# Transformer block with modulation, differential attention, MLP and two gated attention layers

A Trainium2 kernel in raw Bass, and a series of changes to it. Each change is traced through the code, then its result is given.

The kernel takes 256 tokens of width 2048 through one modulated block with differential attention and an MLP, then two gated attention layers and a final norm. SP streams weight units into four `raw` slots, and PE multiplies operands split into a rounded part and a remainder, accumulating in the PSUM tensor `acc`. Gated attention runs in rounds: PE writes scores to `turn`, DVE masks them into `sm`, ACT exponentiates, PE transposes the probabilities through bank 0 of `aux`, ACT copies them to `pT`, and PE accumulates the output in bank 1 of `aux`. Every engine runs its own stream with loops over blocks, heads or key groups, and many tensors share memory. Only semaphores order the engines, with awaited values computed from round, pair and loop index by `plus`.

## The inputs

The reference program's inputs, by name, type and shape:

~~~text
x: float32 [1, 256, 2048]
c: float32 [1, 2048]
ctx: float32 [1, 256, 2048]
c_ctx: float32 [2048]
w_mod: float32 [1, 2048, 12288]
b_mod: float32 [1, 12288]
norm_attn_w: float32 [1, 2048]
w_in: float32 [1, 2048, 8192]
q_norm_w: float32 [1, 64]
k_norm_w: float32 [1, 64]
lambda_q1: float32 [1, 64]
lambda_k1: float32 [1, 64]
lambda_q2: float32 [1, 64]
lambda_k2: float32 [1, 64]
subln_w: float32 [1, 128]
pool_w: float32 [1, 4, 256, 256]
pool_scale: float32 [1, 1024]
w_a_up: float32 [1, 1024, 2048]
w_b_up: float32 [1, 1024, 2048]
w_o: float32 [1, 2048, 2048]
norm_mlp_w: float32 [1, 2048]
w_ff1: float32 [1, 2048, 8192]
w_ff2: float32 [1, 8192, 2048]
positions_2: int32 [1, 256]
norm_w_2: float32 [2, 2048]
final_norm_w_2: float32 [2048]
a_w_in_2: float32 [1, 2048, 4608]
a_sinks_2: float32 [1, 32]
a_w_out_2: float32 [1, 2048, 2048]
b_w_in_2: float32 [1, 2048, 5728]
b_cmp_k_pos_2: float32 [1, 32, 64]
b_cmp_k_w1_2: float32 [1, 2048, 256]
b_cmp_k_w2_2: float32 [1, 256, 64]
b_cmp_v_pos_2: float32 [1, 32, 64]
b_cmp_v_w1_2: float32 [1, 2048, 256]
b_cmp_v_w2_2: float32 [1, 256, 64]
b_w_out_2: float32 [1, 2048, 2048]
c_w_in_2: float32 [0, 2048, 8192]
c_conv_w_2: float32 [0, 3, 2048]
c_w_out_2: float32 [0, 2048, 2048]
~~~

## The kernel

This version passes the check below. Parts that the changes do not touch are left out, as marked.

~~~python
from contextlib import ExitStack
import concourse.bass as bass
import concourse.mybir as mybir
import numpy as np
F32, F32R, I32 = mybir.dt.float32, mybir.dt.float32r, mybir.dt.int32
ACT = mybir.ActivationFunctionType
ALU = mybir.AluOpType
AX = mybir.AxisListType
P = 128
D = 2048
KT = D // P
NW = 512
UK = 4
L = 256
T = L // P
HEADS1, VD = 8, 128
W1 = 1024
EPS1, EPS2 = 1e-6, 1e-5
LAM_INIT = 0.8 - 0.6
HD = 64
KVG = 4
HG = 8
NC = 15
NEG = -1.0e30
B_GATES = 96
ROT = 8
PHASES = [("mod1", 32, 8), ("ctx", 16, 4), ("in", 64, 16), ("up", 16, 8), ("mod2", 64, 16), ("wo", 16, 4),
          ("mlp", 128, 48), ("a_in", 36, 9), ("a_out", 16, 4), ("b_att", 32, 8), ("b_z", 16, 4),
          ("b_out", 16, 4)]
UNIT, GROUP = {}, {}
UNITS = _g = 0
# ... lines 32 to 34 left out
BUILDS = [("ctx", 8), ("x", 8), ("pool", 4), ("heads", 4), ("mix", 8), ("mlp", 8), ("hidden", 32),
          ("a", 8), ("a_o", 8), ("b", 8), ("b_o", 8)]
BUILD = {}
# ... lines 38 to 41 left out
RMS = {"rows": 0, "att1": 4, "mlp": 28, "a": 29, "b": 30, "final": 31}
ROUND_A, ROUND_B = 0, 8
V_NORM1, V_NORM2, V_NORM_A, V_NORM_B, V_POOL, V_SUBLN, V_KPOS, V_VPOS, V_END = 0, 16, 32, 48, 64, 72, 73, 89, 105
def plus(base, step, i):
    return base if i is None else base + step * i
def dit_kernel(nc, a, out):
    ctx = ExitStack()
    sb = lambda n, s, d=F32: ctx.enter_context(nc.sbuf_tensor(n, s, d))
    sem = lambda n: ctx.enter_context(nc.semaphore(n))
# ... lines 51 to 56 left out
    with nc.sbuf_tensor("hhi", [P, 8, L], F32R) as hhi, nc.sbuf_tensor("hlo", [P, 8, L], F32R) as hlo:
# ... lines 58 to 112 left out
    sm = v3(qkv[:, 6144:8192], L)
    pT = v3(qkv[:, 8192:9216], NW)
    kTs = qkv[0:HD, 9216:10240]
    kTw = z2[0:HD, 0, 0:1024]
    kdup = z2[:, 0, 1024:2048].rearrange("p (t g n) -> p t g n", t=T, g=KVG)
    kcT = z2[:, 1, 0:1024]
    cmpv = z2[0:NC, 1, 0:256]
    blkT = z2[:, 1, 1024:1984].rearrange("p (l g c) -> p l g c", l=16, g=KVG)
    w1c = v3(rows, 256)
    w2c = qkv[:, 8192:8448].rearrange("p (w k n) -> p w k n", w=2, k=2)
    hx, hy, hz = sm[0:60, 0, :], sm[0:60, 1, :], sm[0:60, 2, :]
    hT = v3(qkv[:, 6144 + 768:6144 + 888], 60)
    rope_t = [qkv[:, 6144 + 512 * n:6144 + 512 * (n + 1)] for n in range(4)]
    causal, windowed = tab[:, 0:384], tab[:, 384:640]
    cmp_mask, cmp_any = tab[:, 640:670], tab[:, 670:672]
    otmp = z2[:, 1, 512:1024]
    fin_w = big[:, 0:2048]
    acc = ctx.enter_context(nc.psum_tensor("acc", [P, 4, NW], F32))
    turn = ctx.enter_context(nc.psum_tensor("turn", [P, 2, NW], F32))
    aux = ctx.enter_context(nc.psum_tensor("aux", [P, 2, NW], F32))
    aux_flat = aux[:, :, :].rearrange("p b n -> p (b n)")
    turn_flat = turn[:, :, :].rearrange("p b n -> p (b n)")
    raw_in = [sem(f"raw_in{i}") for i in range(4)]
    hi_ready, lo_ready = sem("hi_ready"), sem("lo_ready")
    units_used = sem("units_used")
    acc_freed = sem("acc_freed")
    turned = sem("turned")
    hi_rounded, xt_ready = sem("hi_rounded"), sem("xt_ready")
    act_chain, dve_chain = sem("act_chain"), sem("dve_chain")
    params_in, setup_turned, cols_ready = sem("params_in"), sem("setup_turned"), sem("cols_ready")
    silu_exp, modw_ready = sem("silu_exp"), sem("modw_ready")
# ... lines 144 to 150 left out
    pool_in, pooled, pooled_copied = sem("pool_in"), sem("pooled"), sem("pooled_copied")
    slab_ready, slab_turned, slabT_ready = sem("slab_ready"), sem("slab_turned"), sem("slabT_ready")
    scores1, max1, exp1, attn1 = sem("scores1"), sem("max1"), sem("exp1"), sem("attn1")
    attn_turned, attnT_ready, head_out, head_done = sem("attn_turned"), sem("attnT_ready"), sem("head_out"), sem("head_done")
    head_sq = sem("head_sq")
    mixed, x_in, squared, res_done, norm_done = sem("mixed"), sem("x_in"), sem("squared"), sem("res_done"), sem("norm_done")
    masks_in, roped, kT_turned, kT_ready = sem("masks_in"), sem("roped"), sem("kT_turned"), sem("kT_ready")
    qs_ready, q_turned, qT_ready = sem("qs_ready"), sem("q_turned"), sem("qT_ready")
    scores2, masked2, max2, exp2, sink_arg, sink_exp = (sem(n) for n in ("scores2", "masked2", "max2", "exp2", "sink_arg", "sink_exp"))
    probs_turned, probsT_ready, out2, out2_taken = (sem(n) for n in ("probs_turned", "probsT_ready", "out2", "out2_taken"))
    cmp_w_in, dup_ready, cmp_turned, cmp_copied, blk_ready, hid_ready = (sem(n) for n in (
        "cmp_w_in", "dup_ready", "cmp_turned", "cmp_copied", "blk_ready", "hid_ready"))
    gelu_x, gelu_arg, gelu_tanh, gelu_done, hT_turned, hT_ready, cmp_out, cmp_stored = (sem(n) for n in (
        "gelu_x", "gelu_arg", "gelu_tanh", "gelu_done", "hT_turned", "hT_ready", "cmp_out", "cmp_stored"))
    gates_done, gated, fin_in, out_sent = sem("gates_done"), sem("gated"), sem("fin_in"), sem("out_sent")
    def apart(eng, signal, value, passed):
        eng.wait_ge(signal, value)
        eng.sem_inc(passed, 1)
    def chained(eng, signal):
        count = [0, 0]
        def link(ins, i=None):
            count[0] += 1
            ins.then_inc(signal, 1)
            eng.wait_ge(signal, plus(count[0], count[1], i))
        def looped(per, turns):
            count[1] = per
            start = count[0]
            def end():
                assert count[0] - start == per, (count[0] - start, per)
                count[0], count[1] = start + per * turns, 0
            return end
        return link, looped
    block = ctx.enter_context(nc.Block())
    @block.sync
    def _(sp):
        def load(u, src, i=None, per=0):
            if not (u < 4 and i is None):
                sp.wait_ge(lo_ready, plus(u - 3, per, i))
            sp.dma_start(raw[:, u % 4], src.rearrange("(k p) n -> p k n", p=P)).then_inc(raw_in[u % 4], 16)
        def column_blocks(name, w, first, blocks, c0=0, k_units=4, skip=0):
            with sp.Fori(0, blocks) as j:
                for k in range(k_units):
                    load(UNIT[name] + first + k, w[k * 512:(k + 1) * 512, bass.ds(c0 + j * NW, NW)], j, k_units)
        for k in range(4):
            load(k, a["w_mod"][k * 512:(k + 1) * 512, 0:NW])
        with sp.Fori(1, 8) as j:
            for k in range(4):
                sp.wait_ge(lo_ready, 4 * j + (k - 3))
                sp.dma_start(raw[:, k], a["w_mod"][k * 512:(k + 1) * 512, bass.ds(j * NW, NW)]
                             .rearrange("(k p) n -> p k n", p=P)).then_inc(raw_in[k], 16)
        column_blocks("ctx", a["w_in"], 0, 4, c0=W1)
        column_blocks("in", a["w_in"], 0, 16)
        with sp.Fori(0, 4) as j:
            for n, w in enumerate((a["w_a_up"], a["w_b_up"])):
                for k in range(2):
                    load(UNIT["up"] + 2 * n + k, w[k * 512:(k + 1) * 512, bass.ds(j * NW, NW)], j, 4)
        column_blocks("mod2", a["w_mod"], 0, 16, c0=2 * D)
        column_blocks("wo", a["w_o"], 0, 4)
        with sp.Fori(0, 8) as e:
            for n in range(2):
                for k in range(4):
                    load(UNIT["mlp"] + 4 * n + k,
                         a["w_ff1"][k * 512:(k + 1) * 512, bass.ds(e * W1 + n * NW, NW)], e, 16)
            for n in range(4):
                for k in range(2):
                    load(UNIT["mlp"] + 8 + 2 * n + k,
                         a["w_ff2"][bass.ds(e * W1 + k * 512, 512), n * NW:(n + 1) * NW], e, 16)
        column_blocks("a_in", a["a_w_in"], 0, 9)
        column_blocks("a_out", a["a_w_out"], 0, 4)
        column_blocks("b_att", a["b_w_in"], 0, 8)
        column_blocks("b_z", a["b_w_in"], 0, 4, c0=D + 6 * KVG * HD + B_GATES)
        column_blocks("b_out", a["b_w_out"], 0, 4)
        sp.wait_ge(norm_done, 1)
        sp.dma_start(out.rearrange("(t p) n -> p t n", p=P), rows3).then_inc(out_sent, 16)
        sp.wait_ge(out_sent, 16)
    @block.gpsimd
    def _(pool):
        pool.memset(neghalf[:, :], -0.5).then_inc(half_set, 1)
        small = [
            (ident[:, :], a["c_ident"]), (sel[:, :], a["c_sel"]),
            (vec1[0:96, :], a["b_mod"].rearrange("(r n) -> r n", n=P)),
            (vec1[96:112, :], a["c"].rearrange("(r n) -> r n", n=P)),
            (vec1[112:128, :], a["c_ctx"].rearrange("(r n) -> r n", n=P)),
            (vec2[V_NORM1:V_NORM2, :], a["norm_attn_w"].rearrange("(r n) -> r n", n=P)),
            (vec2[V_NORM2:V_NORM_A, :], a["norm_mlp_w"].rearrange("(r n) -> r n", n=P)),
            (vec2[V_NORM_A:V_POOL, :], a["norm_w"].rearrange("l (r n) -> (l r) n", n=P)),
            (vec2[V_POOL:V_SUBLN, :], a["pool_scale"].rearrange("(r n) -> r n", n=P)),
            (vec2[V_SUBLN:V_KPOS, :], a["subln_w"].rearrange("(r n) -> r n", n=P)),
            (vec2[V_KPOS:V_VPOS, :], a["kpos"].rearrange("(l two) d -> l (two d)", two=2)),
            (vec2[V_VPOS:V_END, :], a["vpos"].rearrange("(l two) d -> l (two d)", two=2)),
            (rows3, a["ctx"].rearrange("(t p) n -> p t n", p=P)),
            (res3, a["x"].rearrange("(t p) n -> p t n", p=P)),
            (qkw[:, 0, :], a["q_norm_w"].partition_broadcast(P)), (qkw[:, 1, :], a["k_norm_w"].partition_broadcast(P)),
            (rcos, a["c_cos"]), (rsin, a["c_sin"]), (invf[:, 0, :], a["c_invf"]),
            (pos2[:, :], a["positions"].rearrange("(t p) -> p t", p=P)),
            (sinks[:, :], a["sinks"].partition_broadcast(P)),
        ] + [(lamv[:, n, :], a[f"lam{n}"].partition_broadcast(P)) for n in range(4)]
        assert len(small) == 25
        for dst, src in small:
            slow = {"allow_slow_non_contiguous": True} if dst.dtype == I32 else {}
            pool.dma_start(dst, src, **slow).then_inc(params_in, 16)
        pool.wait_ge(half_set, 1)
        def root(n, width, i=None, per=0):
            pool.wait_ge(mean_ready, plus(n + 1, per, i))
            pool.tensor_tensor(rstd[:, 0:width], mean[:, 0:width], neghalf[:, 0:width], ALU.pow).then_inc(rstd_ready, 1)
        with pool.Fori(0, 4) as i:
            root(RMS["rows"], 1, i, 1)
        pool.wait_ge(turned, BUILD["x"])
        pool.dma_start(band, a["c_band"]).then_inc(pool_in, 16)
        pool.dma_start(poolw, a["pool_w"].rearrange("g (c p) n -> p g c n", p=P)).then_inc(pool_in, 16)
        with pool.Fori(0, HEADS1) as h:
            root(RMS["att1"], 12, h, 3)
            for t in range(T):
                root(RMS["att1"] + 1 + t, 1, h, 3)
        pool.wait_ge(turned, BUILD["mix"])
        pool.dma_start(tab[:, 0:672], a["c_masks"]).then_inc(masks_in, 16)
        pool.wait_ge(acc_freed, GROUP["mod2"])
        pool.dma_start(ga_b, a["b_mod"][2 * D:3 * D].partition_broadcast(P)).then_inc(bias_in, 16)
        pool.dma_start(gm_b, a["b_mod"][5 * D:6 * D].partition_broadcast(P)).then_inc(bias_in, 16)
        pool.dma_start(res3, a["x"].rearrange("(t p) n -> p t n", p=P)).then_inc(x_in, 16)
        root(RMS["mlp"], 2)
        root(RMS["a"], 2)
        root(RMS["b"], 2)
        pool.wait_ge(turned, BUILD["b"] + 8)
        for n, (w1, w2) in enumerate((("kw1", "kw2"), ("vw1", "vw2"))):
            if n:
                pool.wait_ge(hid_ready, n)
            else:
                pool.wait_ge(out2, 4 * ROUND_B)
            pool.dma_start(w1c, a[w1].rearrange("(k p) n -> p k n", p=P)).then_inc(cmp_w_in, 16)
            pool.dma_start(w2c[:, n], a[w2].rearrange("(k p) n -> p k n", p=P)).then_inc(cmp_w_in, 16)
        pool.wait_ge(acc_freed, GROUP["b_z"] + 1)
        pool.dma_start(fin_w, a["final_norm_w"].partition_broadcast(P)).then_inc(fin_in, 16)
        root(RMS["final"], 2)
    @block.scalar
    def _(act):
# ... lines 287 to 294 left out
        def group_done(last, i=None, per=0):
            act.wait_ge(units_used, plus(last + 1, per, i))
        def banks(g):
            return acc[:, 2 * (g % 2):2 * (g % 2) + 2, :]
        def build(g, k, dst, scale=None, shift=None, i=None, per=0):
            bank = turn[:, g % 2, :]
            act.wait_ge(turned, plus(g + 1, per, i))
            out2 = dst[:, k:k + 2, :].rearrange("p k n -> p (k n)")
            if scale is None:
                act.activation(out2, bank, ACT.Copy).then_inc(hi_rounded, 1)
            elif shift is None:
                for n in range(2):
                    ins = act.activation(dst[:, k + n, :], bank[:, n * L:(n + 1) * L], ACT.Copy, scale=scale(k + n))
                ins.then_inc(hi_rounded, 1)
            else:
                if g % 8 >= 2:
                    act.wait_ge(xt_ready, g - 1)
                for n in range(2):
                    ins = act.activation(mtmp[:, g % 2, n * L:(n + 1) * L], bank[:, n * L:(n + 1) * L],
                                         ACT.Identity, scale=scale(k + n), bias=shift(k + n))
                link(ins)
                act.activation(out2, mtmp[:, g % 2, :], ACT.Copy).then_inc(hi_rounded, 1)
        act.wait_ge(setup_turned, 1)
        act.activation(cols1[:, :], aux[:, 0, 0:P], ACT.Copy)
# ... lines 319 to 328 left out
        with act.Fori(0, 4) as i:
            act.activation(junk, arena[:, bass.ds(i * D, D)], ACT.Square, accum_out=lam[:, 6:7]).then_inc(sumsq_ready, 1)
            for n in range(2):
                split(u0 + 4 * n + 2, 4, i, 8)
                if n == 0:
                    act.wait_ge(modcol_ready, i)
                group_done(u0 + 4 * n + 3, i, 8)
                act.activation(modrow[0:4, n, :], acc[0:4, 2 * n, :], ACT.Copy).then_inc(acc_freed, 1)
# ... lines 337 to 366 left out
        with act.Fori(0, HEADS1) as h:
            act.wait_ge(slab_turned, h + 1)
            act.activation(slabT, aux_flat[:, 0:768], ACT.Copy).then_inc(slabT_ready, 1)
            for t in range(T):
# ... lines 371 to 384 left out
        with act.Fori(0, 8) as i:
            for n in range(2):
                split(u0 + 4 * n + 2, 4, i, 8)
                if n == 0:
                    act.wait_ge(modcol_taken, plus(4, 1, i))
                group_done(u0 + 4 * n + 3, i, 8)
                act.activation(modrow[0:4, n, :], acc[0:4, 2 * n, :], ACT.Copy).then_inc(acc_freed, 1)
# ... lines 392 to 419 left out
        with act.Fori(0, 2) as i:
            for n in range(2):
                split(u0 + 20 + 4 * n + 2, 4, i, 8)
                group_done(u0 + 20 + 4 * n + 3, i, 8)
                act.activation(z2[:, :, bass.ds(i * W1 + n * NW, NW)], banks(1 + n), ACT.Silu).then_inc(acc_freed, 1)
        def turn_keys(n, dst):
            act.wait_ge(kT_turned, n + 1)
            act.activation(dst, turn_flat[0:HD, :], ACT.Copy).then_inc(kT_ready, 1)
        def queries(n, g, per):
            act.wait_ge(q_turned, plus(4 * n, 4, g))
            act.activation(qs, q2[:, :, bass.ds(g * NW, NW)], ACT.Copy).then_inc(qs_ready, 1)
            for b in range(4):
                act.wait_ge(q_turned, plus(4 * n + b + 1, 4, g))
                act.activation(qT[:, 2 * b:2 * b + 2].rearrange("p h t n -> p (h t n)"), turn[0:HD, b % 2, :], ACT.Copy)\
                   .then_inc(qT_ready, 1)
        def attend(r, g, per, keys, sink=False):
            act.wait_ge(max2, plus(r + 1, per, g))
            for p in range(4):
                for h in (2 * p, 2 * p + 1):
                    ins = act.activation(sm[:, h, 0:keys], sm[:, h, 0:keys], ACT.Exp, bias=m8[:, h:h + 1],
                                         accum_out=s8[:, h:h + 1])
                ins.then_inc(exp2, 1)
            if sink:
                act.wait_ge(sink_arg, plus(r + 1, per, g))
                act.activation(lam[:, :], lam[:, :], ACT.Exp).then_inc(sink_exp, 1)
            for p in range(4):
                act.wait_ge(probs_turned, plus(4 * r + p + 1, 4 * per, g))
                if p >= 1:
                    act.wait_ge(out2, plus(4 * r + p - 1, 4 * per, g))
                else:
                    act.wait_ge(out2, plus(4 * r, 4 * per, g))
                kt = -(-keys // P)
                rows_ = min(keys, P)
                act.activation(pT[0:rows_, p % 2, 0:2 * kt * P], aux[0:rows_, 0, 0:2 * kt * P], ACT.Copy)\
                   .then_inc(probsT_ready, 1)
        turn_keys(0, kTs)
        with act.Fori(0, KVG) as g:
# ... lines 457 to 479 left out
        for n in range(2):
# ... lines 481 to 489 left out
            if n == 0:
                act.activation(cmpk[:, :], aux[0:HD, 0, 0:60], ACT.Copy).then_inc(cmp_stored, 1)
            else:
                act.activation(cmpv, aux[0:NC, 0, 0:256], ACT.Copy).then_inc(cmp_stored, 1)
        turn_keys(1, kTs)
        turn_keys(2, kTw)
# ... lines 496 to 501 left out
        with act.Fori(0, 2) as i:
            for n in range(2):
                split(u0 + 4 * n + 2, 4, i, 8)
                group_done(u0 + 4 * n + 3, i, 8)
                act.activation(z2[:, :, bass.ds(i * W1 + n * NW, NW)], banks(g0 + n), ACT.Silu).then_inc(acc_freed, 1)
        for g in range(8):
            build(BUILD["b_o"] + g, 2 * g, xhi)
# ... lines 509 to 512 left out
    def _(dve):
# ... lines 514 to 525 left out
        def build(g, k, hi, lo, scale=None, shift=False, i=None, per=0):
            dve.wait_ge(hi_rounded, plus(g + 1, per, i))
            bank = turn[:, g % 2, :]
            flat = lambda x: x[:, k:k + 2, :].rearrange("p k n -> p (k n)")
            if shift:
                dve.tensor_tensor(flat(lo), mtmp[:, g % 2, :], flat(hi).bitcast(F32), ALU.subtract).then_inc(xt_ready, 1)
            elif scale is None:
                dve.tensor_tensor(flat(lo), bank, flat(hi).bitcast(F32), ALU.subtract).then_inc(xt_ready, 1)
            else:
                for n in range(2):
                    ins = dve.scalar_tensor_tensor(lo[:, k + n, :], bank[:, n * L:(n + 1) * L], scale(k + n),
                                                   hi[:, k + n, :].bitcast(F32), ALU.mult, ALU.subtract)
                ins.then_inc(xt_ready, 1)
        def left_operand_of_conditions():
            link(dve.memset(xhi[:, :, 0:P].bitcast(F32), 0.0))
# ... lines 541 to 543 left out
        def rms_rows(n, eps, dst, src, width):
            for t in range(T):
                ins = dve.tensor_tensor_reduce(out=dst[:, t], in0=src[:, t], in1=src[:, t], scale=1.0, scalar=0.0,
                                               op0=ALU.mult, op1=ALU.add, accum_out=mean[:, t:t + 1])
            link(ins)
            dve.tensor_scalar(mean[:, 0:T], mean[:, 0:T], 1.0 / width, eps, ALU.mult, ALU.add).then_inc(mean_ready, 1)
            dve.wait_ge(rstd_ready, n + 1)
            for t in range(T):
                ins = dve.tensor_scalar(dst[:, t], src[:, t], rstd[:, t:t + 1], None, ALU.mult)
            return ins
# ... lines 554 to 556 left out
        for n in range(2):
            ins = dve.tensor_tensor_reduce(out=junk[:, 0:HD], in0=lamv[:, 2 * n, :], in1=lamv[:, 2 * n + 1, :], scale=1.0,
                                           scalar=0.0, op0=ALU.mult, op1=ALU.add, accum_out=lam[:, n:n + 1])
            link(ins) if n == 0 else ins.then_inc(lam_sum, 1)
        dve.wait_ge(lam_done, 1)
        link(dve.tensor_tensor(lam[:, 4:5], lam[:, 2:3], lam[:, 3:4], ALU.subtract))
# ... lines 563 to 587 left out
        with dve.Fori(0, 4) as i:
# ... lines 589 to 596 left out
            split(u0 + 8, 2, i, 8)
            dve.wait_ge(modcol_ready, i + 1)
            dve.tensor_copy(modcol[:, bass.ds(i * 16, 16)], aux[:, 1, 0:16]).then_inc(modcol_taken, 1)
            end()
        mc = modcol[:, :].rearrange("p (s c) -> p c s", c=2)
        dve.wait_ge(modcol_taken, 4)
        for c, (sc, sh) in enumerate(((scale_x, shift_x), (scale_ctx, shift_ctx))):
            link(dve.tensor_tensor(sc[:, :], mc[:, c, 16:32], cols1[:, 16:32], ALU.add))
# ... lines 605 to 619 left out
        with dve.Fori(0, HEADS1) as h:
# ... lines 621 to 626 left out
            link(dve.tensor_tensor(slab3.rearrange("p s (c d) -> p s c d", c=2), src.rearrange("p s (c d) -> p s c d", c=2),
                                   bc(rstd[:, 0:12].rearrange("p (s c) -> p s c", c=2).unsqueeze(3), [P, 6, 2, HD]), ALU.mult), h)
            dve.wait_ge(slab_turned, h)
            dve.tensor_tensor(slab.rearrange("p s (c d) -> p s c d", c=2), slab3.rearrange("p s (c d) -> p s c d", c=2),
                              bc(cosw.unsqueeze(2), [P, 6, 2, HD]), ALU.mult)
# ... lines 632 to 674 left out
        def broadcast(dst, first, n0):
            with dve.Fori(0, 2) as i:
                for n in range(2):
                    split(u0 + first + 4 * n + 2, 4, i, 8)
                dve.wait_ge(modcol_ready, plus(n0 + 1, 1, i))
                part = dst[:, bass.ds(i * W1, W1)]
                dve.tensor_tensor(part, aux_flat, part, ALU.add).then_inc(modcol_taken, 1)
        broadcast(ga_b, 0, 4)
        with dve.Fori(0, 4) as i:
            for n in range(2):
                split(u0 + 16 + 4 * n + 2, 4, i, 8)
            dve.wait_ge(modcol_ready, plus(7, 1, i))
            dve.tensor_copy(modcol[:, bass.ds(i * 16, 16)], aux[:, 1, 0:16]).then_inc(modcol_taken, 1)
        broadcast(gm_b, 48, 10)
        link(dve.tensor_tensor(scale_x[:, :], mc[:, 0, 16:32], cols1[:, 64:80], ALU.add))
# ... lines 690 to 693 left out
        dve.wait_ge(x_in, 16)
        u0, g0 = UNIT["wo"], GROUP["wo"]
        with dve.Fori(0, 2) as i:
            end = looped(2, 2)
            for n in range(2):
                split(u0 + 4 * n + 2, 4, i, 8)
                group_done(u0 + 4 * n + 3, i, 8)
                cols = bass.ds(i * W1 + n * NW, NW)
                link(dve.tensor_tensor(mtmp, banks(n), bc(ga_b[:, cols].unsqueeze(1), [P, T, NW]), ALU.mult), i)
                dve.tensor_tensor(res3[:, :, cols], res3[:, :, cols], mtmp, ALU.add).then_inc(acc_freed, 1)
            end()
        dve.wait_ge(acc_freed, GROUP["mlp"])
        rms_rows(RMS["mlp"], EPS1, rows3, res3, D).then_inc(normed, 1)
        for g in range(8):
            build(BUILD["mlp"] + g, 2 * g, xhi, xlo, shift=True)
        dve.wait_ge(xt_ready, BUILD["hidden"])
        link(dve.memset(yacc, 0.0))
        u0, g0 = UNIT["mlp"], GROUP["mlp"]
        with dve.Fori(0, 8) as e:
            for n in range(2):
                split(u0 + 4 * n + 2, 4, e, 16)
                dve.wait_ge(acc_freed, plus(g0 + n + 1, 6, e))
                part = hid[:, :, n * NW:(n + 1) * NW]
                dve.tensor_tensor(part, part, part, ALU.mult).then_inc(squared, 1)
            for g in range(4):
                build(BUILD["hidden"] + g, 2 * g, hhi, hlo, i=e, per=4)
            for n in range(4):
                split(u0 + 10 + 2 * n, 2, e, 16)
                group_done(u0 + 9 + 2 * n, e, 16)
                part = yacc[:, :, n * NW:(n + 1) * NW]
                dve.tensor_tensor(part, banks(n), part, ALU.add).then_inc(acc_freed, 1)
# ... lines 725 to 733 left out
        def rotate(x, n_heads):
            x1, x2 = x[:, :, :, 0:ROT], x[:, :, :, ROT:2 * ROT]
            shape = [P, T, n_heads, ROT]
            cos, sin = (bc(w[:, :, :].unsqueeze(2), shape) for w in (ropc, rops))
            tmp = [r[:, 0:T * n_heads * ROT].rearrange("p (t h d) -> p t h d", t=T, d=ROT) for r in rope_t]
            for dst, src, w in ((tmp[0], x1, cos), (tmp[1], x2, sin), (tmp[2], x2, cos), (tmp[3], x1, sin)):
                ins = dve.tensor_tensor(dst, src, w, ALU.mult)
            link(ins)
            dve.tensor_tensor(x1, tmp[0], tmp[1], ALU.subtract)
            ins = dve.tensor_tensor(x2, tmp[2], tmp[3], ALU.add)
            return ins
        heads_of = lambda x, n: x.rearrange("p t (h d) -> p t h d", h=n)
        link(rotate(heads_of(q2, 32), 32))
        rotate(heads_of(kv_a[:, :, 0:256], KVG), KVG).then_inc(roped, 1)
        def attend(r, g, per, mask, keys, t, sink=False, any_key=None, gate=None, first=True):
            for p in range(4):
                apart(dve, scores2, plus(4 * r + p + 1, 4 * per, g), dve_passed)
                for h in (2 * p, 2 * p + 1):
                    ins = dve.tensor_tensor_reduce(out=sm[:, h, 0:keys], in0=turn[:, p % 2, (h % 2) * L:(h % 2) * L + keys],
                                                   in1=mask, scale=1.0, scalar=3 * NEG, op0=ALU.add, op1=ALU.max,
                                                   accum_out=m8[:, h:h + 1])
                ins.then_inc(masked2, 1)
            dve.wait_ge(masked2, plus(4 * r + 4, 4 * per, g))
            if sink:
                link(dve.tensor_tensor(m8[:, :], m8[:, :], sinks[:, bass.ds(g * HG, HG)], ALU.max), g)
            if any_key is not None:
                link(dve.tensor_scalar(m8[:, :], m8[:, :], any_key, None, ALU.mult), g)
            dve.tensor_scalar(m8[:, :], m8[:, :], -1.0, None, ALU.mult).then_inc(max2, 1)
            if sink:
                dve.wait_ge(max2, plus(r + 1, per, g))
                dve.tensor_tensor(lam[:, :], m8[:, :], sinks[:, bass.ds(g * HG, HG)], ALU.add).then_inc(sink_arg, 1)
                dve.wait_ge(sink_exp, plus(r + 1, per, g))
                dve.wait_ge(exp2, plus(4 * r + 4, 4 * per, g))
                link(dve.tensor_tensor(s8[:, :], s8[:, :], lam[:, :], ALU.add), g)
            else:
                dve.wait_ge(exp2, plus(4 * r + 4, 4 * per, g))
            if any_key is not None:
                link(dve.tensor_scalar(s8[:, :], s8[:, :], 1.0e-30, None, ALU.max), g)
            link(dve.reciprocal(s8[:, :], s8[:, :]), g)
            if gate is not None:
                link(dve.tensor_tensor(s8[:, :], s8[:, :], gate_b[:, t, bass.ds(gate * 32 + g * HG, HG)], ALU.mult), g)
            dve.wait_ge(out2, plus(4 * r + 4, 4 * per, g))
            o = aux[:, 1, :].rearrange("p (h d) -> p h d", h=HG)
            dst = rows3[:, t, bass.ds(g * NW, NW)]
            w = bc(s8[:, :].unsqueeze(2), [P, HG, HD])
            if first:
                dve.tensor_tensor(dst.rearrange("p (h d) -> p h d", h=HG), o, w, ALU.mult).then_inc(out2_taken, 1)
            else:
                ot = otmp.rearrange("p (h d) -> p h d", h=HG)
                dve.wait_ge(out2_taken, plus(r, per, g))
                dve.tensor_tensor(ot, o, w, ALU.mult).then_inc(out2_taken, 1)
                dve.wait_ge(out2_taken, plus(r + 1, per, g))
                link(dve.tensor_tensor(dst, dst, otmp, ALU.add), g)
        dve.wait_ge(masks_in, 16)
        with dve.Fori(0, KVG) as g:
            end = looped(6, KVG)
            attend(ROUND_A, g, 2, causal[:, 0:P], P, 0, sink=True)
            attend(ROUND_A + 1, g, 2, windowed, L, 1, sink=True)
            end()
        dve.wait_ge(out2_taken, ROUND_B)
        dve.tensor_tensor(rows3, rows3, z2, ALU.mult).then_inc(gated, 1)
        for g in range(8):
            build(BUILD["a_o"] + g, 2 * g, xhi, xlo)
        def residual(name, turns):
            u0, g0 = UNIT[name], GROUP[name]
            with dve.Fori(0, turns) as i:
                for n in range(2):
                    split(u0 + 4 * n + 2, 4, i, 8)
                    group_done(u0 + 4 * n + 3, i, 8)
                    part = res3[:, :, bass.ds(i * W1 + n * NW, NW)]
                    dve.tensor_tensor(part, banks(g0 + n), part, ALU.add).then_inc(acc_freed, 1)
        residual("a_out", 2)
        dve.wait_ge(acc_freed, GROUP["b_att"])
        rms_rows(RMS["b"], EPS2, rows3, res3, D).then_inc(normed, 1)
        for g in range(8):
# ... lines 809 to 813 left out
        link(rotate(heads_of(kv6[:, :, 512:768], KVG), KVG))
        rotate(heads_of(kv6[:, :, 1024:1280], KVG), KVG).then_inc(roped, 1)
        for n in range(2):
            if n:
# ... lines 818 to 848 left out
        dve.wait_ge(acc_freed, GROUP["b_out"])
        dve.tensor_tensor(rows3, rows3, z2, ALU.mult).then_inc(gated, 1)
        for g in range(8):
            build(BUILD["b_o"] + g, 2 * g, xhi, xlo)
        residual("b_out", 1)
        u0, g0 = UNIT["b_out"], GROUP["b_out"]
        for n in (2, 3):
            split(u0 + 4 * n + 2, 4)
            group_done(u0 + 4 * n + 3)
            part = res3[:, :, n * NW:(n + 1) * NW]
            dve.tensor_tensor(part, banks(g0 + n), part, ALU.add).then_inc(acc_freed, 1)
        dve.wait_ge(acc_freed, g0 + 4)
        link(rms_rows(RMS["final"], EPS2, rows3, res3, D))
        dve.wait_ge(fin_in, 16)
        dve.tensor_tensor(rows3, rows3, bc(fin_w.unsqueeze(1), [P, T, D]), ALU.mult).then_inc(norm_done, 1)
    @block.tensor
    def _(pe):
        def product(u0, g, k_units, k_first=0, hi=xhi, lo=xlo, built=None, i=None, per=0, g_count=0, g_per=0, width=NW,
                    wait_build=None):
            if g_count >= 2:
                pe.wait_ge(acc_freed, plus(g_count - 1, g_per, i))
            for k in range(k_units):
                u = u0 + k
                pe.wait_ge(lo_ready, plus(u + 1, per, i))
                if built is not None:
                    built(k)
                for kk in range(UK):
                    kt = k_first + UK * k + kk
                    w_hi, w_lo = whi[:, u % 2, kk, 0:width], wlo[:, u % 2, kk, 0:width]
                    for t in range(T):
                        bank = acc[:, 2 * (g % 2) + t, 0:width]
                        tok = slice(t * P, (t + 1) * P)
                        pe.matmul(bank, hi[:, kt, tok], w_hi, start=kt == k_first, stop=False)
                        pe.matmul(bank, hi[:, kt, tok], w_lo, start=False, stop=False)
                        mm = pe.matmul(bank, lo[:, kt, tok], w_hi, start=False, stop=kt == k_first + UK * k_units - 1)
                mm.then_inc(units_used, 1)
        def condition(u0, g, i, per, g_count, g_per):
            if isinstance(g_count, int) and g_count >= 1:
                pe.wait_ge(acc_freed, plus(g_count - 1, g_per, i))
            for k in range(4):
                u = u0 + k
                pe.wait_ge(lo_ready, plus(u + 1, per, i))
                for kk in range(UK):
                    kt = UK * k + kk
                    pe.matmul(acc[:, 2 * (g % 2), :], xhi[:, kt, 0:P], whi[:, u % 2, kk], start=kt == 0, stop=False)
                    mm = pe.matmul(acc[:, 2 * (g % 2), :], xhi[:, kt, 0:P], wlo[:, u % 2, kk], start=False,
                                   stop=kt == KT - 1)
                mm.then_inc(units_used, 1)
        def condition_columns():
            for n in range(2):
                for s in range(4):
                    o = 2 * (4 * n + s)
                    mm = pe.matmul(aux[:, 1, o:o + 2], modrow[0:4, n, s * P:(s + 1) * P], sel[0:4, P:P + 2],
                                   start=True, stop=True)
            mm.then_inc(modcol_ready, 1)
        def turn_rows(name, src, pairs=8, i=None, per=0, ready=None):
            for g in range(pairs):
                n = BUILD[name] + g
                if ready is not None:
                    ready(g)
                if n >= 2:
                    pe.wait_ge(xt_ready, plus(n - 1, per, i))
                for k in range(2):
                    for t in range(T):
                        mm = pe.transpose(turn[:, n % 2, k * L + t * P:k * L + (t + 1) * P],
                                          src[:, t, (2 * g + k) * P:(2 * g + k + 1) * P], ident[:, :])
                mm.then_inc(turned, 1)
        def built(name, i=None, per=0):
            return lambda k: pe.wait_ge(xt_ready, plus(BUILD[name] + 2 * k + 2, per, i))
        def groups(name, turns, first=0, build=None, i_width=2):
            with pe.Fori(0, turns) as i:
                for n in range(2):
                    product(UNIT[name] + 4 * (first + n), GROUP[name] + first + n, 4, built=built(build), i=i, per=8,
                            g_count=GROUP[name] + first + n, g_per=2)
        pe.wait_ge(params_in, 16 * 25)
        pe.transpose(aux[:, 0, 0:P], vec1, ident[:, :])
        pe.transpose(aux[:, 0, P:P + V_END], vec2[0:V_END, :], ident[0:V_END, 0:V_END]).then_inc(setup_turned, 1)
        pe.wait_ge(modw_ready, 1)
        pe.wait_ge(cols_ready, 1)
        with pe.Fori(0, 4) as i:
            for n in range(2):
                if n == 0:
                    pe.wait_ge(acc_freed, 2 * i)
                condition(UNIT["mod1"] + 4 * n, n, i, 8, 0, 2)
            pe.wait_ge(acc_freed, plus(2, 2, i))
            pe.wait_ge(modcol_taken, i)
            condition_columns()
        pe.wait_ge(normed, 4)
        turn_rows("ctx", rows3)
        groups("ctx", 2, build="ctx")
        turn_rows("x", res3)
        groups("in", 8, build="x")
        pe.wait_ge(pool_in, 32)
        pe.wait_ge(acc_freed, GROUP["in"] + 8)
        for b in range(4):
            if b >= 2:
                pe.wait_ge(pooled_copied, b - 1)
            for n in range(2):
                s = 2 * b + n
                for t in range(T):
                    mm = pe.matmul(turn[:, b % 2, n * L:(n + 1) * L], u_rows[:, t, s * P:(s + 1) * P], band[:, t, s // 2, :],
# ... lines 950 to 952 left out
        for g in range(4):
            n = BUILD["pool"] + g
            if g >= 2:
                pe.wait_ge(xt_ready, n - 1)
            for d in range(2):
                for c in range(2):
                    mm = pe.matmul(turn[:, n % 2, d * L:(d + 1) * L], poolw[:, g, c, d * P:(d + 1) * P],
                                   dT[:, 2 * g + c, :], start=c == 0, stop=c == 1)
            mm.then_inc(turned, 1)
        pe.wait_ge(xt_ready, BUILD["heads"])
        with pe.Fori(0, HEADS1) as h:
            pe.wait_ge(slab_ready, h + 1)
            pe.wait_ge(head_sq, 2 * h)
            for s in range(6):
                mm = pe.transpose(aux_flat[:, s * P:(s + 1) * P], slab[:, s, :], ident[:, :])
            mm.then_inc(slab_turned, 1)
            pe.wait_ge(slabT_ready, h + 1)
            for t in range(T):
# ... lines 971 to 992 left out
        def conditions(first, turns, n0, post):
            with pe.Fori(0, turns) as i:
                for n in range(2):
                    condition(u0 + 4 * (first + n), n, i, 8, g0 + first + n, 2)
                pe.wait_ge(acc_freed, plus(g0 + first + 2, 2, i))
                pe.wait_ge(modcol_taken, plus(n0, 1, i))
                post()
        def broadcast_rows():
            for n in range(2):
                mm = pe.matmul(aux[:, n, :], sel[0:4, 0:P], modrow[0:4, n, :], start=True, stop=True)
            mm.then_inc(modcol_ready, 1)
        conditions(0, 2, 4, broadcast_rows)
        conditions(4, 4, 6, condition_columns)
# ... lines 1006 to 1019 left out
                product(u0 + 8 + 2 * n, n, 2, 0, hhi, hlo, built("hidden", e, 4), e, 16, g0 + 2 + n, 6)
        pe.wait_ge(normed, 6)
        turn_rows("a", rows3)
        groups("a_in", 2, build="a")
        u0, g0 = UNIT["a_in"], GROUP["a_in"]
        product(u0 + 16, 0, 4, built=built("a"), g_count=g0 + 4)
        groups("a_in", 2, first=5, build="a")
        def turn_keys(keys, n):
            for g in range(KVG):
                for t in range(T):
                    mm = pe.transpose(turn_flat[0:HD, g * L + t * P:g * L + (t + 1) * P], keys[:, t, g * HD:(g + 1) * HD],
                                      ident[:, :])
            mm.then_inc(kT_turned, 1)
            pe.wait_ge(kT_ready, n + 1)
        def queries(n, g):
            apart(pe, qs_ready, plus(n + 1, 1, g), pe_passed)
            for b in range(4):
                if b >= 2:
                    apart(pe, qT_ready, plus(4 * n + b - 1, 4, g), pe_passed)
                for h in range(2):
                    for t in range(T):
                        o = (2 * h + t) * P
                        hh = 2 * b + h
                        mm = pe.transpose(turn[0:HD, b % 2, o:o + P], qs[:, t, hh * HD:(hh + 1) * HD], ident[:, :])
                mm.then_inc(q_turned, 1)
            pe.wait_ge(qT_ready, plus(4 * n + 4, 4, g))
        def attend(r, g, per, t, keys, kT_of, v_of):
            for p in range(4):
                apart(pe, masked2, plus(4 * r + max(p - 1, 0), 4 * per, g), pe_passed)
                for h in range(2):
                    mm = pe.matmul(turn[:, p % 2, h * L:h * L + keys], qT[:, 2 * p + h, t, :], kT_of(keys),
                                   start=True, stop=True)
                mm.then_inc(scores2, 1)
            kt = -(-keys // P)
            n = min(keys, P)
            pe.wait_ge(out2_taken, plus(r, per, g))
            for p in range(4):
                pe.wait_ge(exp2, plus(4 * r + p + 1, 4 * per, g))
                pe.wait_ge(probsT_ready, plus(4 * r + p, 4 * per, g))
                for h in range(2):
                    for k in range(kt):
                        o = (h * kt + k) * P
                        mm = pe.transpose(aux[0:n, 0, o:o + P], sm[:, 2 * p + h, k * P:k * P + n], ident[:, :])
                mm.then_inc(probs_turned, 1)
                apart(pe, probsT_ready, plus(4 * r + p + 1, 4 * per, g), pe_passed)
                for h in range(2):
                    for k in range(kt):
                        o = (h * kt + k) * P
                        hh = 2 * p + h
                        mm = pe.matmul(aux[:, 1, hh * HD:(hh + 1) * HD], pT[0:n, p % 2, o:o + P], v_of(k, n),
                                       start=k == 0, stop=k == kt - 1)
                mm.then_inc(out2, 1)
        pe.wait_ge(roped, 1)
        turn_keys(kv_a, 0)
        with pe.Fori(0, KVG) as g:
            queries(0, g)
            for t in range(T):
                attend(ROUND_A + t, g, 2, t, (t + 1) * P, lambda n: kTs[:, bass.ds(g * L, n)],
                       lambda k, n: kv_a[:, k, bass.ds(256 + g * HD, HD)])
        pe.wait_ge(gated, 1)
# ... lines 1080 to 1087 left out
        for n in range(2):
            pe.wait_ge(dup_ready, n + 1)
            pe.wait_ge(xt_ready, BUILD["b_o"])
            for g in range(KVG):
                for t in range(T):
# ... lines 1093 to 1113 left out
            mm.then_inc(cmp_out, 1)
            pe.wait_ge(cmp_stored, n + 1)
        pe.wait_ge(roped, 2)
        turn_keys(kv6[:, :, 512:768], 1)
        turn_keys(kv6[:, :, 1024:1280], 2)
# ... lines 1119 to 1169 left out
NAMES = {
# ... lines 1171 to 1178 left out
def kernel(**inputs):
# ... lines 1180 to 1189 left out
    aps = {n: nc.dram_tensor(f"in_{n}", x.shape, mybir.dt.from_np(x.dtype), kind="ExternalInput").ap()
           for n, x in arrays.items()}
    out = nc.dram_tensor("out_y", (L, D), F32, kind="ExternalOutput").ap()
# ... lines 1193 to 1196 left out
~~~

## The check

Each version is built for the chip and then run in the instruction-level simulator with its race detector on. The run must end, and the outputs must be finite and agree with the reference within bounds. A version can fail by a data race (a PSUM bank conflict among them), a semaphore race, a deadlock, NaN or inf, wrong values, a read of memory that it has not written, or a refusal by the build. The simulator fills memory that was never written with NaN and refuses most reads of bytes that still belong to an earlier tile.

## Change 1, to the kernel above

This one passes the check and is taken as given; a later change starts from it.

~~~diff
--- before.py
+++ after.py
@@ -1032,10 +1032,10 @@
             mm.then_inc(kT_turned, 1)
             pe.wait_ge(kT_ready, n + 1)
         def queries(n, g):
-            apart(pe, qs_ready, plus(n + 1, 1, g), pe_passed)
+            pe.wait_ge(qs_ready, plus(n + 1, 1, g))
             for b in range(4):
                 if b >= 2:
-                    apart(pe, qT_ready, plus(4 * n + b - 1, 4, g), pe_passed)
+                    pe.wait_ge(qT_ready, plus(4 * n + b - 1, 4, g))
                 for h in range(2):
                     for t in range(T):
                         o = (2 * h + t) * P
@@ -1045,7 +1045,10 @@
             pe.wait_ge(qT_ready, plus(4 * n + 4, 4, g))
         def attend(r, g, per, t, keys, kT_of, v_of):
             for p in range(4):
-                apart(pe, masked2, plus(4 * r + max(p - 1, 0), 4 * per, g), pe_passed)
+                if p >= 2:
+                    pe.wait_ge(masked2, plus(4 * r + p - 1, 4 * per, g))
+                else:
+                    pe.wait_ge(masked2, plus(4 * r, 4 * per, g))
                 for h in range(2):
                     mm = pe.matmul(turn[:, p % 2, h * L:h * L + keys], qT[:, 2 * p + h, t, :], kT_of(keys),
                                    start=True, stop=True)
@@ -1061,7 +1064,7 @@
                         o = (h * kt + k) * P
                         mm = pe.transpose(aux[0:n, 0, o:o + P], sm[:, 2 * p + h, k * P:k * P + n], ident[:, :])
                 mm.then_inc(probs_turned, 1)
-                apart(pe, probsT_ready, plus(4 * r + p + 1, 4 * per, g), pe_passed)
+                pe.wait_ge(probsT_ready, plus(4 * r + p + 1, 4 * per, g))
                 for h in range(2):
                     for k in range(kt):
                         o = (h * kt + k) * P
~~~

## Change 2, to the kernel above

~~~diff
--- before.py
+++ after.py
@@ -125,7 +125,7 @@
     rope_t = [qkv[:, 6144 + 512 * n:6144 + 512 * (n + 1)] for n in range(4)]
     causal, windowed = tab[:, 0:384], tab[:, 384:640]
     cmp_mask, cmp_any = tab[:, 640:670], tab[:, 670:672]
-    otmp = z2[:, 1, 512:1024]
+    otmp = qs[:, 1, :]
     fin_w = big[:, 0:2048]
     acc = ctx.enter_context(nc.psum_tensor("acc", [P, 4, NW], F32))
     turn = ctx.enter_context(nc.psum_tensor("turn", [P, 2, NW], F32))
~~~

The change moves otmp, the scratch of the later DVE attend rounds, from the second half of z2[:, 1, 0:1024] to qs[:, 1, :]. Two things are to be checked: whether the PE transposes of queries have finished reading qs before DVE writes otmp, and whether the ACT copy into qs for the next g comes after DVE's last read of otmp.

In the printed lines PE reads `qs` only in the transposes of `queries`, which raise `q_turned`. ACT waits for each count, copies the block and raises `qT_ready`; PE waits for `4 * n + 4 + 4 * g` before any score matmul. DVE waits for `scores2`, and later for `out2` at `4 * r + 4`, before it writes `otmp`. The transposes are over by then, so this order holds.

In a round with `first=False`, DVE waits for that `out2`, writes `ot`, waits for its own `out2_taken`, and then reads `otmp` in `dve.tensor_tensor(dst, dst, otmp, ALU.add)`. ACT's last DVE signal of such a round is `max2`, raised before all of this. At `p = 3` ACT waits for `probs_turned` and for `out2` at `4 * r + 2`, copies into `pT` and is finished, while the output matmuls of pair 3 are still to come.

For the next `g`, ACT waits only for `q_turned` at `4 * n + 4 * g`, which the previous group's transposes reached long before. It then writes all of `qs`, including `qs[:, 1, :]`. No semaphore places that write after DVE's add: a data race on the shared bytes.

Verdict: it fails with a data race.

Result: the version failed with a data race.

~~~text
RaceCondition: Single-core race (core 0)
WRITE(qkv) without proper synchronization with prior op READ(qkv) which is DVE instruction #1281, but this WRITE is only synchronized with DVE instructions through #1277.
Prior Instruction I-3961 : DVE TensorTensor wait:S[out2_taken]>=R[DVE_tmp_3958] out=[dt.float32@arena_set:R[DVE_tmp_3859][[16384, 128], [1, 512]]] in=[dt.float32@arena_set:R[DVE_tmp_3859][[16384, 128], [1, 512]], dt.float32@qkv_set+3584:[[10240, 128], [1, 512]]] op=AluOpType.add  update:S[dve_chain]++1
Current Instruction I-2096 : ACT Activation out=[dt.float32@qkv_set+3072:[[10240, 128], [1, 1024]]] in=[dt.float32@arena_set:R[Activation_tmp_2094][[16384, 128], [2048, 2], [1, 512]], 0, 1, 0] func=ActivationFunctionType.Copy  update:S[qs_ready]++1
~~~

## Change 3, on top of change 1

This one passes the check and is taken as given; a later change starts from it.

~~~diff
--- before.py
+++ after.py
@@ -1032,10 +1032,10 @@
             mm.then_inc(kT_turned, 1)
             pe.wait_ge(kT_ready, n + 1)
         def queries(n, g):
-            pe.wait_ge(qs_ready, plus(n + 1, 1, g))
+            apart(pe, qs_ready, plus(n + 1, 1, g), pe_passed)
             for b in range(4):
                 if b >= 2:
-                    pe.wait_ge(qT_ready, plus(4 * n + b - 1, 4, g))
+                    apart(pe, qT_ready, plus(4 * n + b - 1, 4, g), pe_passed)
                 for h in range(2):
                     for t in range(T):
                         o = (2 * h + t) * P
~~~

## Change 4, on top of change 3

~~~diff
--- before.py
+++ after.py
@@ -1049,6 +1049,7 @@
                     pe.wait_ge(masked2, plus(4 * r + p - 1, 4 * per, g))
                 else:
                     pe.wait_ge(masked2, plus(4 * r, 4 * per, g))
+                pe.wait_ge(kT_ready, 1 if r < ROUND_B else 3)
                 for h in range(2):
                     mm = pe.matmul(turn[:, p % 2, h * L:h * L + keys], qT[:, 2 * p + h, t, :], kT_of(keys),
                                    start=True, stop=True)
@@ -1065,6 +1066,8 @@
                         mm = pe.transpose(aux[0:n, 0, o:o + P], sm[:, 2 * p + h, k * P:k * P + n], ident[:, :])
                 mm.then_inc(probs_turned, 1)
                 pe.wait_ge(probsT_ready, plus(4 * r + p + 1, 4 * per, g))
+                if n < P:
+                    pe.wait_ge(cmp_stored, 2)
                 for h in range(2):
                     for k in range(kt):
                         o = (h * kt + k) * P
~~~

The change adds to the PE attend a wait on kT_ready before the score matmuls and, where n is below P, a wait on cmp_stored before the output matmuls. Two things are to be checked: whether kT_ready and cmp_stored reach the awaited values without later PE work, and whether the waits in attend order its matmuls after the other engines' accesses to turn and pT.

ACT raises `kT_ready` once in each of its `turn_keys` calls, 0, 1 and 2. PE's own `turn_keys` ends with `pe.wait_ge(kT_ready, n + 1)`, so PE has seen 1 before the printed loop of rounds 0 and 1. There `keys` is 128 or 256, `n` equals `P`, and no wait on `cmp_stored` is emitted. ACT raises `cmp_stored` after filling `cmpk` and again after `cmpv`; PE waits for `n + 1` in each of those two passes. It then runs `turn_keys` 1 and 2, ending at `kT_ready` 3. The later rounds use the keys made there, so both counts already stand at 3 and 2 and hang on no later PE instruction.

The new waits are added to the old ones. With `g = 3`, `r = 0`, `p = 2`, `masked2` is awaited at 25: 24 pairs of three groups and pair 0, the last reader of bank 0. `probsT_ready` is awaited at 27, which counts the third ACT copy of the round, into slot 0 of `pT`. Both precede their matmuls on PE, so the accesses to `turn` and `pT` stay ordered.

Verdict: it passes the check.

Result: the version passed the check.

## Change 5, to the kernel above

~~~diff
--- before.py
+++ after.py
@@ -790,7 +790,7 @@
             attend(ROUND_A, g, 2, causal[:, 0:P], P, 0, sink=True)
             attend(ROUND_A + 1, g, 2, windowed, L, 1, sink=True)
             end()
-        dve.wait_ge(out2_taken, ROUND_B)
+        dve.wait_ge(out2_taken, 1 + ROUND_B)
         dve.tensor_tensor(rows3, rows3, z2, ALU.mult).then_inc(gated, 1)
         for g in range(8):
             build(BUILD["a_o"] + g, 2 * g, xhi, xlo)
@@ -863,6 +863,8 @@
         dve.tensor_tensor(rows3, rows3, bc(fin_w.unsqueeze(1), [P, T, D]), ALU.mult).then_inc(norm_done, 1)
     @block.tensor
     def _(pe):
+        for signal in (modcol_ready, slab_turned, out2, q_turned):
+            pe.sem_inc(signal, 1)
         def product(u0, g, k_units, k_first=0, hi=xhi, lo=xlo, built=None, i=None, per=0, g_count=0, g_per=0, width=NW,
                     wait_build=None):
             if g_count >= 2:
@@ -927,11 +929,9 @@
         pe.wait_ge(cols_ready, 1)
         with pe.Fori(0, 4) as i:
             for n in range(2):
-                if n == 0:
-                    pe.wait_ge(acc_freed, 2 * i)
                 condition(UNIT["mod1"] + 4 * n, n, i, 8, 0, 2)
             pe.wait_ge(acc_freed, plus(2, 2, i))
-            pe.wait_ge(modcol_taken, i)
+            pe.wait_ge(modcol_taken, 1 + i)
             condition_columns()
         pe.wait_ge(normed, 4)
         turn_rows("ctx", rows3)
~~~

The change makes PE increment modcol_ready, slab_turned, out2 and q_turned once at its start, raises one wait each on modcol_taken and out2_taken by one, and drops an acc_freed wait. Two things are to be checked: whether DVE's wait on modcol_ready still places its read of aux after condition_columns, and whether out2_taken can reach 1 + ROUND_B before DVE gates rows3.

PE's first instructions are now `pe.sem_inc(signal, 1)`, so `modcol_ready` is 1 before any matmul. In its first printed loop DVE waits for `modcol_ready` at `i + 1`, which is 1 at `i = 0`, and then copies `aux[:, 1, 0:16]`. Bank 1 of `aux` gets its first data from `condition_columns`; the two setup transposes write only `aux[:, 0, ...]`.

PE in turn waits for `modcol_taken` at `1 + i` before `condition_columns`. At `i = 0` it needs the increment that rides on DVE's copy. The read is thus not merely able to come early: it always precedes the first write, and DVE reads PSUM that nobody has written. On a chip it would copy whatever the bank held into `modcol`.

`out2_taken` is a second fault. In the printed lines DVE's attend alone raises it, 2 rounds times 4 groups, 8 before the gate, while the gate waits for 9 and would never pass. That point lies far behind the first modulation loop, so the read of `aux` is met first. The dropped `acc_freed` wait is harmless: the previous trip already waited for `2 * i`.

Verdict: it reads memory that it has not written, or goes out of bounds.

Result: the version read memory that it had not written, or went out of bounds.

~~~text
RuntimeError: Attempt to read data for psum tensor aux (id: 3) accessed memory that's uninitialized
~~~
